# A change to a kernel

A Trainium2 kernel in raw Bass. Each change is traced through the code before it is run; then its result is given, and at the end why.

## The inputs

From the reference program:

~~~python
D_MODEL = 1024
BATCH = 1
SEQ = 256
DEPTH = 2
CHUNK = 64
D_MIX = 1024
RWKV_HEADS = 6
RWKV_HEAD_DIM = 64
RWKV_WIDTH = 384
DECAY_LORA = 64
ICLR_LORA = 64
GATE_LORA = 128
RWKV_IN = 1408
RWKV_GN_EPS = 64e-5
S5_GROUPS = 16
S5_GROUP_CH = 16
S5_WIDTH = 256
S5_STATE = 64
S5_MIN_STEP = 1e-3
S5_MAX_STEP = 1e-1
ATTN_HEADS = 6
ATTN_HEAD_DIM = 64
ATTN_WIDTH = 384
LEFT_CHUNKS = 8
BAND_CHUNKS = 9
BAND = 576
MAX_REL = 128
N_IN = 2816
D_FF = 2816
N_EXPERTS = 8
TOP_K = 2
N_DENSE_LAYERS = (DEPTH + 1) // 2
N_MOE_LAYERS = DEPTH // 2
RMS_EPS = 1e-6
kernel_name = 'hybrid_chunk_streaming_block'
~~~

The reference program's inputs, by name, type and shape:

~~~text
x: float32 [1, 256, 1024]
norm_mix_pre: float32 [2, 1024]
norm_mix_post: float32 [2, 1024]
norm_ffn_pre: float32 [2, 1024]
norm_ffn_post: float32 [2, 1024]
w_in: float32 [2, 1024, 2816]
w_out: float32 [2, 1024, 1024]
rwkv_mu: float32 [2, 1408]
rwkv_w0: float32 [2, 384]
rwkv_w_up: float32 [2, 64, 384]
rwkv_a0: float32 [2, 384]
rwkv_a_up: float32 [2, 64, 384]
rwkv_g_up: float32 [2, 128, 384]
rwkv_k_k: float32 [2, 384]
rwkv_k_a: float32 [2, 384]
rwkv_r_k: float32 [2, 6, 64]
rwkv_ln_w: float32 [2, 384]
rwkv_ln_b: float32 [2, 384]
s5_a_re: float32 [2, 16, 64]
s5_a_im: float32 [2, 16, 64]
s5_log_step: float32 [2, 16]
s5_b_re: float32 [2, 16, 64, 16]
s5_b_im: float32 [2, 16, 64, 16]
s5_c_re: float32 [2, 16, 16, 64]
s5_c_im: float32 [2, 16, 16, 64]
s5_d: float32 [2, 16, 16]
s5_w_glu: float32 [2, 256, 256]
s5_b_glu: float32 [2, 256]
s5_norm: float32 [2, 256]
attn_rel_bias: float32 [2, 6, 257]
attn_norm: float32 [2, 384]
ffn_w_gate: float32 [1, 1024, 2816]
ffn_w_up: float32 [1, 1024, 2816]
ffn_w_down: float32 [1, 2816, 1024]
moe_router: float32 [1, 1024, 8]
moe_w_gate: float32 [1, 8, 1024, 2816]
moe_w_up: float32 [1, 8, 1024, 2816]
moe_w_down: float32 [1, 8, 2816, 1024]
~~~

## The kernel

This version passes the check below. Parts that the changes do not touch are left out, as marked.

~~~python
from contextlib import ExitStack
import numpy as np
import concourse.bass as bass
from concourse import mybir
F32 = mybir.dt.float32
F32R = mybir.dt.float32r
ALU = mybir.AluOpType
ACT = mybir.ActivationFunctionType
AX = mybir.AxisListType
P = 128
D = 1024
S = 256
NT = S // P
KD = D // P
LAYERS = 2
EXPERTS = 8
MORE = 3
COLUMNS = EXPERTS + MORE + 1
F = 2816
FC = 256
CHUNKS = F // FC
WIN = 2816
WT = WIN // P
UNIT = 2048
UNITS = 7
USES = []
# ... lines 27 to 29 left out
NUSES = len(USES)
SPLIT_PLACE = [0, 1, 2, 3] * 6 + [0, 1, 2] * 3
AHEAD = 3
assert NUSES == len(SPLIT_PLACE) == 33
EPS = 1e-6
GN_EPS = 64e-5
NEG_HALF_EXP = -0.6065306597126334
TWO_PI = 6.283185307179586
TWO_PI_HI = 6.28125
TWO_PI_LO = TWO_PI - TWO_PI_HI
ROUND = 12582912.0
GELU_C = 0.7978845608028654
COLS = {}
# ... lines 43 to 48 left out
NCOL = _at
LEVELS = 7
CONST = {}
# ... lines 52 to 56 left out
NCONST = _at
def constants():
    i = np.arange(P)
    s, t = i[:, None], i[None, :]
    strict, incl = (s < t), (s <= t)
    level = [((s // (2 * m)) == (t // (2 * m))) & (s % (2 * m) < m) & (t % (2 * m) >= m)
             for m in (1 << np.arange(LEVELS))]
    scan = np.ones((P, S))
    scan[:, ::P] = 0
    parts = [np.eye(P), np.ones((P, P)), (s // 64) == (t // 64), strict, incl, *level, scan,
             np.broadcast_to(i, (P, P))]
    return np.concatenate([np.asarray(a, np.float32) for a in parts], axis=1)
ARENA = {}
def _place(start, items):
    at = start
    for name, n in items:
        ARENA[name] = (at, n)
        at += n
    return at
RING_END = UNITS * UNIT
# ... lines 77 to 80 left out
SCRATCH = _end
# ... lines 82 to 84 left out
MIX_END = SCRATCH + 18432
assert _end <= MIX_END
ARENA_END = _place(MIX_END, [("natural", 2304), ("bonus", 768), ("g", 768)])
# ... lines 88 to 102 left out
SMALL = {}
# ... lines 104 to 112 left out
    def __init__(self):
        self.at = {}
        self.per = {}
        self.final = False
class Engine:
    def __init__(self, name, sems, steps):
        self.name, self.sems, self.steps = name, sems, steps
        self.count, self.part, self.i, self.start = 0, "before", None, 0
    def step(self, name=None):
        self.count += 1
        if name is not None:
            self.steps.at[name] = (self.name, self.count, self.part)
        return self.sems[self.name], 1
    def enter(self, i):
        self.part, self.i, self.start = "loop", i, self.count
    def leave(self, total):
        self.steps.per[self.name] = self.count - self.start
        self.part, self.i, self.count = "after", total, self.start
    def value(self, engine, value, part, back=0):
        if part != "before":
            value = value + self.steps.per.get(engine, 1) * (self.i - back)
        return self.sems[engine], value
    def last(self):
        part = self.part
        if part != "before" and self.count == self.start:
            part = "loop"
        return self.value(self.name, self.count, part)
    def at(self, name, back=0):
        if name not in self.steps.at and self.steps.final:
            raise KeyError(name)
        engine, value, part = self.steps.at.get(name, ("pe", 1 << 12, "before"))
        return self.value(engine, value, part, back)
def build(nc, steps, io):
    ctx = ExitStack()
    with ctx:
        arena = ctx.enter_context(nc.sbuf_tensor("arena", [P, SCRATCH], F32))
        with nc.sbuf_tensor("scratch", [P, ARENA_END - SCRATCH], F32) as scratch:
            pass
        split = ctx.enter_context(nc.sbuf_tensor("split", [P, 4, 2, UNIT], F32R))
        hTr = ctx.enter_context(nc.sbuf_tensor("hTr", [P, 2, KD, S], F32R))
        actTr = ctx.enter_context(nc.sbuf_tensor("actTr", [P, 2, 2, 2, P], F32R))
        ps = ctx.enter_context(nc.psum_tensor("ps", [P, 8, 512], F32))
        sems = {n: ctx.enter_context(nc.semaphore(f"{n}_done")) for n in ("pe", "act", "dve", "pool")}
        unit_filled = [ctx.enter_context(nc.semaphore(f"unit_filled{i}")) for i in range(UNITS)]
        x_loaded = ctx.enter_context(nc.semaphore("x_loaded"))
        const_loaded = ctx.enter_context(nc.semaphore("const_loaded"))
        params_loaded = ctx.enter_context(nc.semaphore("params_loaded"))
        bias_loaded = ctx.enter_context(nc.semaphore("bias_loaded"))
        gain_loaded = ctx.enter_context(nc.semaphore("gain_loaded"))
        router_loaded = ctx.enter_context(nc.semaphore("router_loaded"))
        out_stored = ctx.enter_context(nc.semaphore("out_stored"))
        def V(name, *dims):
            at, n = ARENA[name]
            size = int(np.prod(dims)) if dims else n
            a = arena[:, at:at + size] if at < SCRATCH else scratch[:, at - SCRATCH:at - SCRATCH + size]
            if len(dims) > 1:
                names = "abcd"[:len(dims)]
                a = a.rearrange(f"p ({' '.join(names)}) -> p {' '.join(names)}", **dict(zip(names, dims)))
            return a
        def C(name):
            at, n = CONST[name]
            return V("const")[:, at:at + n]
        def col(name, i=None):
            at, n = COLS[name]
            c = V("cols")
            return c[:, at:at + n] if i is None else c[:, at + i:at + i + 1]
        def sm(name, i=None, n=1):
            at, k = SMALL[name]
            s = V("small")
            return s[:, at:at + k] if i is None else s[:, at + i:at + i + n]
        def unit(i):
            return arena[:, i * UNIT:(i + 1) * UNIT]
        x, hT, hn = V("x", NT, D), V("hT", KD, S), V("hn", NT, D)
        ident, ones, ones_head = C("ident"), C("ones"), C("ones_head")
        E = V("E", 2, 8, S)
        pT, pm = V("pT", 11, 257), V("pm", 11, S)
        AR = V("AR", 3, NT, 2, P)
        kh, bh = V("kh", 3, S), V("bh", 3, S)
        natural = V("natural", 3, NT, 384)
        MAT = V("MAT", 12, 4, P)
# ... lines 193 to 195 left out
        def bc(a, n):
            return a.unsqueeze(2).to_broadcast([P, a.shape[1], n])
        ffn_sum, hTe, y_sb = V("ffn_sum", NT, D), V("hTe", KD, P), V("y")
        disp, gated, gatedT = V("disp", NT, P), V("gated", NT, P), V("gatedT", NT, P)
# ... lines 200 to 204 left out
        for L in range(LAYERS):
# ... lines 206 to 209 left out
        number = {u: k for k, u in enumerate(statics)}
        def place(kind, L, g):
            return number[(kind, L, g)] % UNITS
        def filled(kind, L, g):
            k = number[(kind, L, g)]
            return unit_filled[k % UNITS], 16 * (k // UNITS + 1)
        def filled_of_pass(k, i):
            per_pass = len(range(k % UNITS, NUSES, UNITS))
            return unit_filled[k % UNITS], 16 * (len(statics) // UNITS + k // UNITS + 1) + i * (16 * per_pass)
        def before(k, places):
            same = [q for q in range(NUSES) if places[q] == places[k]]
            earlier = [q for q in same if q < k]
            return (earlier[-1], 0) if earlier else (same[-1], 1)
        turn_before = {USES.index((max(j - 1, 0), 2)) if j else USES.index((2, 0)): j for j in range(CHUNKS)}
        LAST_GATE_UP = USES.index((CHUNKS - 1, 1))
        GATHER = 5
        ring_place = [k % UNITS for k in range(NUSES)]
        @block.sync
        def _(sp):
            en = Engine("sp", sems, steps)
            sp.dma_start(V("x", NT, D), io["x"].rearrange("(n p) d -> p n d", p=P)).then_inc(x_loaded, 16)
            sp.dma_start(V("const"), io["const"]).then_inc(const_loaded, 16)
            def params(L):
                for k, name in enumerate(["cols", "b_blk", "c_blk", "w_glu", "lora", "g_up"]):
                    sp.dma_start(V(name), io[name][L]).then_inc(params_loaded, 16)
            params(0)
            sp.dma_start(V("router"), io["router"]).then_inc(router_loaded, 16)
            for k, (kind, L, g) in enumerate(statics):
                if (kind, L, g) == ("win", 1, 0):
                    sp.wait_ge(*en.at("0 ffn hT low 7"))
                    sp.wait_ge(*en.at("0 mix used params"))
                    params(1)
                if (kind, L, g) == ("ffn", 0, UNITS):
                    sp.wait_ge(*en.at("0 mix post gained"))
                    sp.dma_start(V("ffn_gain"), io["ffn_post"][0:1].to_broadcast([P, D])).then_inc(gain_loaded, 16)
                if k >= UNITS:
                    sp.wait_ge(*en.at("%s %d %d read" % statics[k - UNITS]))
                source = {"win": io["w_in"][L], "wout": io["w_out"][L], "ffn": io["ffn"]}[kind]
                sp.dma_start(unit(k % UNITS), source[g]).then_inc(unit_filled[k % UNITS], 16)
                if (kind, g) == ("wout", KD // 2 - 1):
                    sp.wait_ge(*en.at(f"{L} s5 scratch free"))
                    sp.dma_start(V("bias"), io["bias"][L]).then_inc(bias_loaded, 16)
                    sp.dma_start(V("mix_gain"), io["mix_post"][L:L + 1].to_broadcast([P, D])).then_inc(gain_loaded, 16)
            for k in range(UNITS):
                sp.wait_ge(*en.at("%s %d %d read" % statics[len(statics) - UNITS + k]))
                sp.dma_start(unit(k), io["moe"][k]).then_inc(unit_filled[k], 16)
            sp.wait_ge(*en.at("logits psum"))
            sp.dma_start(V("ffn_gain"), io["ffn_post"][1:2].to_broadcast([P, D])).then_inc(gain_loaded, 16)
            sp.wait_ge(*en.at("passes"))
            total = sp.value_load(passes[:, 16:17], min_val=EXPERTS, max_val=EXPERTS + MORE)
            def rest(expert):
                for k in range(UNITS, NUSES):
                    sp.wait_ge(*en.at(f"moe split {k - UNITS}", back=1))
                    sp.dma_start(unit(k % UNITS), io["moe"][expert * NUSES + k]).then_inc(unit_filled[k % UNITS], 16)
            with sp.Fori(1, total) as i:
                en.enter(i)
                rest(sp.value_load(passes[:, bass.ds(i - 1, 1)], min_val=0, max_val=EXPERTS - 1))
                expert = sp.value_load(passes[:, bass.ds(i, 1)], min_val=0, max_val=EXPERTS - 1)
                for k in range(UNITS):
                    sp.wait_ge(*en.at(f"moe split {before(k, ring_place)[0]}", back=1))
                    sp.dma_start(unit(k), io["moe"][expert * NUSES + k]).then_inc(unit_filled[k], 16)
            en.leave(total)
            rest(sp.value_load(passes[:, bass.ds(total - 1, 1)], min_val=0, max_val=EXPERTS - 1))
            sp.wait_ge(*en.at("final"))
            sp.dma_start(io["out"].rearrange("(n p) d -> p n d", p=P), x).then_inc(out_stored, 16)
            sp.wait_ge(out_stored, 16)
        @block.tensor
        def _(t):
            pe = Engine("pe", sems, steps)
            def mm(out, lhsT, rhs, start=True, stop=True, **kw):
                return nc.tensor.matmul(out, lhsT, rhs, start=start, stop=stop, **kw)
            reader = {}
            def take(banks, by):
                for b in banks:
                    for r in reader.get(b, ()):
                        t.wait_ge(*pe.at(r))
                    reader[b] = (by,) if isinstance(by, str) else tuple(by)
            def hidden(L, which):
                for c in range(KD):
                    take([c], f"{L} {which} hT low {c}" if (L, which) == (0, "ffn") else f"{L} {which} hT {c}")
                    for n in range(NT):
                        t.wait_ge(*pe.at(f"{L} {which} hn {n}"))
                        last = nc.tensor.transpose(ps[:, c, n * P:(n + 1) * P], hn[:, n, c * P:(c + 1) * P], ident)
                    last.then_inc(*pe.step(f"{L} {which} hT psum {c}"))
            def ffn(tag, tiles, after=lambda i: None):
                parts, loop = CHUNKS * tiles, pe.part == "loop"
                k = 0
                def same(p):
                    return (p - 2, 0) if p >= 2 else (parts - 1 - (parts - 1 - p) % 2, 1)
                for i in range(CHUNKS + 2):
                    for half in range(2 if i < CHUNKS else 0):
                        t.wait_ge(*pe.at(f"{tag} split {k}"))
                        w = split[:, SPLIT_PLACE[k], :, :].rearrange("p a (c m) -> p a c m", c=4)
                        for n in range(tiles):
                            p = i * tiles + n
                            if half == 0 and (p >= 2 or loop):
                                q, back = same(p)
                                t.wait_ge(*pe.at(f"{tag} act {q}", back=back))
                            for c in range(4):
                                for a, b in ((0, 0), (0, 1), (1, 0)):
                                    last = mm(ps[:, p % 2, :], hTr[:, a, 4 * half + c, n * P:(n + 1) * P], w[:, b, c, :],
                                              start=(half == 0 and c == 0 and (a, b) == (0, 0)),
                                              stop=(half == 1 and c == 3 and (a, b) == (1, 0)), skip_group_check=True)
                            last.then_inc(*pe.step(f"{tag} gate_up {p}" if half else None))
                        steps.at[f"{tag} used {k}"] = ("pe", pe.count, pe.part)
                        k += 1
                    after(i)
                    for n in range(tiles if 1 <= i <= CHUNKS else 0):
                        p = (i - 1) * tiles + n
                        t.wait_ge(*pe.at(f"{tag} act {p}"))
                        if p >= 2 or loop:
                            q, back = same(p)
                            t.wait_ge(*pe.at(f"{tag} actT {q}", back=back))
                        if loop and p < 2:
                            t.wait_ge(*pe.at("moe summed 3"))
                        for m in range(2):
                            last = nc.tensor.transpose(ps[:, 2 + p % 2, m * P:(m + 1) * P],
                                                       act_buf[:, p % 2, m * P:(m + 1) * P], ident)
                        last.then_inc(*pe.step(f"{tag} turned {p}"))
                    if i < 2:
                        continue
                    t.wait_ge(*pe.at(f"{tag} split {k}"))
                    w = split[:, SPLIT_PLACE[k], :, :].rearrange("p a (m d) -> p a m d", m=2)
                    if loop and i == 2:
                        t.wait_ge(*pe.at("moe y taken", back=1))
                    for n in range(tiles):
                        p = (i - 2) * tiles + n
                        t.wait_ge(*pe.at(f"{tag} actT {p}"))
                        for m in range(2):
                            for a, b in ((0, 0), (0, 1), (1, 0)):
                                for h in range(2):
                                    last = mm(ps[:, 4 + 2 * n + h, :], actTr[:, p % 2, a, m, :],
                                              w[:, b, m, h * 512:(h + 1) * 512],
                                              start=(i == 2 and m == 0 and (a, b) == (0, 0)),
                                              stop=(i == CHUNKS + 1 and m == 1 and (a, b) == (1, 0)),
                                              skip_group_check=True)
                        last.then_inc(*pe.step(f"{tag} down {p}"))
                    steps.at[f"{tag} used {k}"] = ("pe", pe.count, pe.part)
                    k += 1
            def gather(tag):
                for b in range(2):
                    for c in range(4 * b, 4 * b + 4):
                        for n in range(NT):
                            last = mm(ps[:, 6 + b, (c % 4) * P:(c % 4 + 1) * P], hn[:, n, c * P:(c + 1) * P],
                                      disp[:, n, :], start=(n == 0), stop=(n == NT - 1))
                    last.then_inc(*pe.step(f"{tag} gathered {b}"))
            def experts():
                t.wait_ge(*pe.at("disp built"))
                gather("first")
                t.wait_ge(*pe.at("first hT low"))
                t.wait_ge(*pe.at("banks cleared"))
                total = t.value_load(passes[:, 16:17], min_val=EXPERTS, max_val=EXPERTS + MORE)
                with t.Fori(0, total) as i:
                    pe.enter(i)
                    t.wait_ge(*pe.at("moe hT low", back=1))
                    def after(i):
                        if i == 0:
                            t.wait_ge(*pe.at("moe summed 3"))
                            for n in range(NT):
                                last = nc.tensor.transpose(ps[:, 6, n * P:(n + 1) * P], gated[:, n, :], ident)
                            last.then_inc(*pe.step("moe gated turned"))
                        if i == GATHER:
                            t.wait_ge(*pe.at("moe disp built"))
                            t.wait_ge(*pe.at("moe gatedT"))
                            gather("moe")
                    ffn("moe", 1, after)
                    t.wait_ge(*pe.at("moe y taken"))
                    t.wait_ge(*pe.at("moe hTe 1"))
                    for q in range(4):
                        n, h = q // 2, q % 2
                        mm(ps[:, (6, 7, 2, 3)[q], :], gatedT[:, n, :], y_sb[:, h * 512:(h + 1) * 512]
                           ).then_inc(*pe.step(f"moe scattered {q}"))
                pe.leave(total)
            def win_tile(L, f):
                return unit(place("win", L, f // 2))[:, (f % 2) * D:(f % 2 + 1) * D].rearrange("p (c m) -> p c m", c=KD)
            t.wait_ge(const_loaded, 16)
            for L in range(LAYERS):
                hidden(L, "mix")
                t.wait_ge(params_loaded, 96 * (L + 1))
                for f in range(19):
                    if f % 2 == 0:
                        t.wait_ge(*filled("win", L, f // 2))
                    if f == 0:
                        for c in range(KD):
                            t.wait_ge(*pe.at(f"{L} mix hT {c}"))
                    take([f % 8], f"{L} proj {f}")
                    w = win_tile(L, f)
# ... lines 397 to 473 left out
                for n in range(NT):
# ... lines 475 to 484 left out
                    PT = V("PT", 3, 4, P)
# ... lines 486 to 533 left out
                def six(out_bank, lhs, rhs, step):
                    for h in range(6):
                        last = mm(ps[:, out_bank + h // 4, (h % 4) * P:(h % 4 + 1) * P], lhs(h), rhs(h),
                                  start=True, stop=True)
                    last.then_inc(*pe.step(step))
# ... lines 539 to 649 left out
        def _(a):
            act = Engine("act", sems, steps)
            fn = nc.scalar.activation
            def rms(L, which):
                if L == 0 and which == "mix":
                    a.wait_ge(x_loaded, 16)
                for n in range(NT):
                    if not (L == 0 and which == "mix"):
                        a.wait_ge(*act.at(f"{L} x ready {which} {n}"))
                    a.wait_ge(*act.last())
                    fn(V("act")[:, 0:D], x[:, n, :], ACT.Square, accum_out=sm("ss", n)).then_inc(*act.step(f"{L} {which} ss {n}"))
                a.wait_ge(*act.at(f"{L} {which} ss mean"))
                a.wait_ge(*act.last())
                fn(sm("sq"), sm("v"), ACT.Sqrt).then_inc(*act.step(f"{L} {which} root"))
                for c in range(KD):
                    a.wait_ge(*act.at(f"{L} {which} hT psum {c}"))
                    a.wait_ge(*act.last())
                    fn(hTr[:, 0, c, :] if (L, which) == (0, "ffn") else hT[:, c, :], ps[:, c, 0:S], ACT.Copy,
                                scale=col("mix_pre" if which == "mix" else "ffn_pre", c)).then_inc(*act.step(f"{L} {which} hT {c}"))
            def high(tag, k, i):
                if tag == "moe":
                    a.wait_ge(*filled_of_pass(k, i))
                    source = unit(k % UNITS)
                else:
                    a.wait_ge(*filled("ffn", 0, k))
                    source = unit(place("ffn", 0, k))
                q, back = before(k, SPLIT_PLACE)
                if back == 0 or tag == "moe":
                    a.wait_ge(*act.at(f"{tag} used {q}", back=back))
                a.wait_ge(*act.last())
                fn(split[:, SPLIT_PLACE[k], 0, :], source, ACT.Copy).then_inc(*act.step(f"{tag} high {k}"))
            def ffn(tag, tiles, i=None):
                parts, loop = CHUNKS * tiles, act.part == "loop"
                for k in range(-AHEAD, NUSES):
                    if k + AHEAD < NUSES:
                        high(tag, k + AHEAD, i)
                    if k < 0:
                        continue
                    chunk, third = USES[k]
                    for n in range(tiles if third == 1 else 0):
                        p = chunk * tiles + n
                        a.wait_ge(*act.at(f"{tag} gate_up {p}"))
                        if p >= 2:
                            a.wait_ge(*act.at(f"{tag} act {p - 2}"))
                        elif loop:
                            a.wait_ge(*act.at(f"{tag} act {parts - 1}", back=1))
                        a.wait_ge(*act.last())
                        fn(act_buf[:, 2 + p % 2, :], ps[:, p % 2, 0:FC], ACT.Silu).then_inc(*act.step(f"{tag} silu {p}"))
                    for n in range(tiles if k in turn_before else 0):
                        p = turn_before[k] * tiles + n
                        a.wait_ge(*act.at(f"{tag} turned {p}"))
                        if p >= 2:
                            a.wait_ge(*act.at(f"{tag} down {p - 2}"))
                        elif loop:
                            a.wait_ge(*act.at(f"{tag} down {parts - 1}", back=1))
                        a.wait_ge(*act.last())
                        fn(actTr[:, p % 2, 0, :, :], ps[:, 2 + p % 2, 0:2 * P].rearrange("p (a b) -> p a b", a=2),
                           ACT.Copy).then_inc(*act.step(f"{tag} actT high {p}"))
                    if loop and k == 2:
                        a.wait_ge(*act.at("moe gated turned"))
                        a.wait_ge(*act.at("moe scattered 3", back=1))
                        a.wait_ge(*act.last())
                        fn(gatedT, ps[:, 6, 0:2 * P].rearrange("p (a b) -> p a b", a=2), ACT.Copy
                           ).then_inc(*act.step("moe gatedT"))
                    if loop and k == LAST_GATE_UP + 1:
                        a.wait_ge(*act.at("moe hTe 1"))
                        a.wait_ge(*act.at(f"moe used {LAST_GATE_UP}"))
                        a.wait_ge(*act.last())
                        fn(hTr[:, 0, :, 0:P], hTe, ACT.Copy).then_inc(*act.step("moe hT high"))
            for L in range(LAYERS):
                a.wait_ge(params_loaded, 96 * (L + 1))
# ... lines 721 to 790 left out
                for n in range(NT):
# ... lines 792 to 798 left out
                    PT = V("PT", 3, 4, P)
# ... lines 800 to 830 left out
                for n in range(NT):
# ... lines 832 to 835 left out
                    a.wait_ge(*act.last())
                    fn(V("sa"), ps[:, 3, 0:384], ACT.Copy).then_inc(*act.step(f"{L} sa {n}"))
                    a.wait_ge(*act.at(f"{L} OT psum {n}"))
                    a.wait_ge(*act.last())
                    fn(V("OT", 3, NT, P)[:, :, n, :], ps[:, 6, 0:384].rearrange("p (a b) -> p a b", a=3),
                                ACT.Copy).then_inc(*act.step(f"{L} OT {n}"))
                a.wait_ge(*act.at(f"{L} centred"))
                a.wait_ge(*act.last())
                fn(V("o2"), V("o1"), ACT.Square).then_inc(*act.step(f"{L} o squared"))
                a.wait_ge(*act.at(f"{L} gn var"))
                a.wait_ge(*act.last())
                fn(V("o2"), V("o2"), ACT.Sqrt).then_inc(*act.step(f"{L} gn root"))
                for n in range(NT):
                    a.wait_ge(*act.at(f"{L} out psum {n}"))
                    a.wait_ge(*act.last())
                    fn(V("natural")[:, 0:D], ps[:, 2 * n:2 * n + 2, :].rearrange("p a b -> p (a b)"),
# ... lines 852 to 854 left out
                fn(sm("sq"), sm("v"), ACT.Sqrt).then_inc(*act.step(f"{L} post root"))
                rms(L, "ffn")
                if L == 0:
                    a.wait_ge(*act.at("0 mixing over"))
                    ffn("ffn", NT)
                else:
                    a.wait_ge(*act.at("gate in"))
# ... lines 862 to 865 left out
                    fn(sm("lg"), sm("lg"), ACT.Exp).then_inc(*act.step("lg exp"))
                    a.wait_ge(*act.at("first hTe 1"))
                    a.wait_ge(*act.last())
                    fn(hTr[:, 0, :, 0:P], hTe, ACT.Copy).then_inc(*act.step("first hT high"))
                    a.wait_ge(*act.at("passes"))
                    total = a.value_load(passes[:, 16:17], min_val=EXPERTS, max_val=EXPERTS + MORE)
                    with a.Fori(0, total) as i:
                        act.enter(i)
                        ffn("moe", 1, i)
                        a.wait_ge(*act.at(f"moe down {CHUNKS - 1}"))
                        a.wait_ge(*act.at("moe scattered 3", back=1))
                        a.wait_ge(*act.last())
                        fn(y_sb, ps[:, 4:6, :].rearrange("p a b -> p (a b)"), ACT.Copy
                           ).then_inc(*act.step("moe y taken"))
                    act.leave(total)
                a.wait_ge(*act.at(f"{L} f ready"))
# ... lines 882 to 888 left out
        def _(v):
            dve = Engine("dve", sems, steps)
            ve = nc.vector
            def tt(out, a0, a1, op, step=None):
                v.wait_ge(*dve.last())
                ve.tensor_tensor(out, a0, a1, op).then_inc(*dve.step(step))
            def ts(out, a0, s1, s2, op0, op1=None, step=None):
                v.wait_ge(*dve.last())
                (ve.tensor_scalar(out, a0, s1, s2, op0, op1) if op1 is not None
                         else ve.tensor_scalar(out, a0, s1, None, op0)).then_inc(*dve.step(step))
            def stt(out, a0, s, a1, op0, op1, step=None):
                v.wait_ge(*dve.last())
                ve.scalar_tensor_tensor(out=out, in0=a0, scalar=s, in1=a1, op0=op0, op1=op1).then_inc(*dve.step(step))
            def rstd(L, what, ssname, rootname, width, n=None):
                for s in ssname:
                    v.wait_ge(*dve.at(s))
                s = (lambda k: sm(k)) if n is None else (lambda k: sm(k, n))
                ts(s("v"), s("ss"), 1.0 / width, EPS, ALU.mult, ALU.add, what)
                v.wait_ge(*dve.at(rootname))
                v.wait_ge(*dve.last())
                ve.reciprocal(s("rstd"), s("sq")).then_inc(*dve.step())
            def normed(L, which):
                rstd(L, f"{L} {which} ss mean", [f"{L} {which} ss {n}" for n in range(NT)], f"{L} {which} root", D)
                for n in range(NT):
                    ts(hn[:, n, :], x[:, n, :], sm("rstd", n), None, ALU.mult, None, f"{L} {which} hn {n}")
# ... lines 914 to 956 left out
                tt(cb[:, 0], s2, s1, ALU.subtract)
                tt(s1, cb[:, 1], bc(fr, 32), ALU.mult)
                stt(cb[:, 1], s1, -1.0, s0, ALU.mult, ALU.subtract, f"{L} c scaled")
            def ffn(tag, tiles, at_use):
                parts, loop = CHUNKS * tiles, dve.part == "loop"
                for k in range(-AHEAD, NUSES):
                    if k + AHEAD < NUSES:
                        u = k + AHEAD
                        source = unit(u % UNITS if loop else place("ffn", 0, u))
                        v.wait_ge(*dve.at(f"{tag} high {u}"))
                        tt(split[:, SPLIT_PLACE[u], 1, :], source, split[:, SPLIT_PLACE[u], 0, :], ALU.subtract,
                           f"{tag} split {u}")
                        steps.at[f"{tag} 0 {u} read"] = ("dve", dve.count, dve.part)
                    if k < 0:
                        continue
                    chunk, third = USES[k]
                    for n in range(tiles if third == 1 else 0):
                        p = chunk * tiles + n
                        v.wait_ge(*dve.at(f"{tag} silu {p}"))
                        if p >= 2:
                            v.wait_ge(*dve.at(f"{tag} turned {p - 2}"))
                        elif loop:
                            v.wait_ge(*dve.at(f"{tag} turned {parts - 1}", back=1))
                        tt(act_buf[:, p % 2, :], act_buf[:, 2 + p % 2, :], ps[:, p % 2, FC:2 * FC], ALU.mult,
                           f"{tag} act {p}")
                    for n in range(tiles if k in turn_before else 0):
                        p = turn_before[k] * tiles + n
                        v.wait_ge(*dve.at(f"{tag} actT high {p}"))
                        tt(actTr[:, p % 2, 1, :, :], ps[:, 2 + p % 2, 0:2 * P].rearrange("p (a b) -> p a b", a=2),
                           actTr[:, p % 2, 0, :, :], ALU.subtract, f"{tag} actT {p}")
                    at_use(k)
            def dispatch(i, name):
                for n in range(NT):
                    at = slot_of[:, n, bass.ds(i, 1)] if dve.part == "loop" else slot_of[:, n, i:i + 1]
                    gate = gate_of[:, n, bass.ds(i, 1)] if dve.part == "loop" else gate_of[:, n, i:i + 1]
                    ts(disp[:, n, :], C("iota"), at, None, ALU.is_equal, None)
                    ts(gated[:, n, :], C("iota"), at, gate, ALU.is_equal, ALU.mult, name)
            def gathered(tag):
                for b in range(2):
                    v.wait_ge(*dve.at(f"{tag} gathered {b}"))
                    tt(hTe[:, 4 * b:4 * b + 4, :], ps[:, 6 + b, :].rearrange("p (c t) -> p c t", c=4),
                       bc(col("ffn_pre")[:, 4 * b:4 * b + 4], P), ALU.mult, f"{tag} hTe {b}")
# ... lines 999 to 1071 left out
            def hT_low(name):
                v.wait_ge(*dve.at(f"{name} hT high"))
                tt(hTr[:, 1, :, 0:P], hTe, hTr[:, 0, :, 0:P], ALU.subtract, f"{name} hT low")
            def summed():
                for q in range(4):
                    n, h = q // 2, q % 2
                    v.wait_ge(*dve.at(f"moe scattered {q}", back=1))
                    part = ffn_sum[:, n, h * 512:(h + 1) * 512]
                    tt(part, part, ps[:, (6, 7, 2, 3)[q], :], ALU.add, f"moe summed {q}" if dve.part == "loop" else None)
            def experts():
                v.wait_ge(*dve.last())
                ve.memset(V("ffn_sum"), 0.0).then_inc(*dve.step())
                dispatch(0, "disp built")
                gathered("first")
                hT_low("first")
                for c in (2, 3, 6, 7):
                    v.wait_ge(*dve.at(f"1 ffn hT {c}"))
                    v.wait_ge(*dve.last())
                    ve.memset(ps[:, c, :], 0.0).then_inc(*dve.step("banks cleared"))
                total = v.value_load(passes[:, 16:17], min_val=EXPERTS, max_val=EXPERTS + MORE)
                with v.Fori(0, total) as i:
                    dve.enter(i)
                    def at_use(k):
                        if k == 0:
                            summed()
                        if k == 3:
                            v.wait_ge(*dve.at("moe gated turned"))
                            dispatch(i + 1, "moe disp built")
                        if USES[k] == (GATHER - 2, 2):
                            gathered("moe")
                        if k == LAST_GATE_UP + 1:
                            hT_low("moe")
                    ffn("moe", 1, at_use)
                dve.leave(total)
                summed()
            for L in range(LAYERS):
                normed(L, "mix")
                v.wait_ge(params_loaded, 96 * (L + 1))
# ... lines 1110 to 1303 left out
                tt(hT[:, 0:3, :].rearrange("p a b -> p (a b)"), o1, V("g"), ALU.mult, f"{L} mixed rwkv")
                steps.at[f"{L} mixing over"] = ("dve", dve.count, dve.part)
                steps.at[f"{L} mix used params"] = ("dve", dve.count, dve.part)
                rstd(L, f"{L} post ss mean", [f"{L} post square {n}" for n in range(NT)], f"{L} post root", D)
                v.wait_ge(gain_loaded, 16 + 32 * L)
                tmp = V("natural")[:, 0:D]
                for n in range(NT):
# ... lines 1311 to 1317 left out
                if L == 0:
                    for c in range(KD):
                        v.wait_ge(*dve.at(f"0 ffn hT {c}"))
                        stt(hTr[:, 1, c, :], ps[:, c, 0:S], col("ffn_pre", c), hTr[:, 0, c, :], ALU.mult, ALU.subtract,
                            f"0 ffn hT low {c}")
# ... lines 1323 to 1341 left out
        def _(g):
            pool = Engine("pool", sems, steps)
            def tt(out, a0, a1, op, step=None):
                g.wait_ge(*pool.last())
                nc.gpsimd.tensor_tensor(out, a0, a1, op).then_inc(*pool.step(step))
            for L in range(LAYERS):
                g.wait_ge(*pool.at(f"{L} c scaled"))
                g.wait_ge(*pool.last())
                nc.gpsimd.memset(E[:, 0, :, 0:1], 1.0).then_inc(*pool.step())
                g.wait_ge(*pool.last())
                nc.gpsimd.memset(E[:, 1, :, 0:1], 0.0).then_inc(*pool.step())
                g.wait_ge(*pool.last())
                nc.gpsimd.tensor_copy(E[:, 0, :, 1], sm("cs", 0, 8)).then_inc(*pool.step())
                g.wait_ge(*pool.last())
                nc.gpsimd.tensor_copy(E[:, 1, :, 1], sm("sn", 0, 8)).then_inc(*pool.step(f"{L} E"))
                m = 2
                w0, w1 = V("natural")[:, 0:1016].rearrange("p (a b) -> p a b", a=8), \
                    V("natural")[:, 1024:2040].rearrange("p (a b) -> p a b", a=8)
                while m < S:
                    for first in (True, False):
                        a0, b0 = (slice(m - 1, m), 1) if first else (slice(1, m), m)
                        out = slice(m, m + 1) if first else slice(m + 1, 2 * m)
                        n = out.stop - out.start
                        br, bi = (E[:, q, :, b0:b0 + 1].to_broadcast([P, 8, n]) for q in range(2))
                        ar, ai = E[:, 0, :, a0], E[:, 1, :, a0]
                        o0, o1 = w0[:, :, 0:n], w1[:, :, 0:n]
                        tt(o0, ar, br, ALU.mult)
                        tt(o1, ai, bi, ALU.mult)
                        tt(E[:, 0, :, out], o0, o1, ALU.subtract)
                        tt(o0, ar, bi, ALU.mult)
                        tt(o1, ai, br, ALU.mult)
                        tt(E[:, 1, :, out], o0, o1, ALU.add, f"{L} E")
                    m *= 2
                for lv in range(1, LEVELS):
                    for n in range(NT):
                        g.wait_ge(*pool.at(f"{L} Pm psum {lv - 1} {n}"))
                        if lv == 1:
                            g.wait_ge(*pool.at(f"{L} T 0 {n}"))
                        level = C("level")[:, lv * P:(lv + 1) * P].unsqueeze(1).to_broadcast([P, 6, P])
                        tt(Am[:, n], MAT[:, n * 6:n * 6 + 6, 0, :], level, ALU.mult, f"{L} Am {lv} {n}")
def kernel(**inputs):
    import concourse.bacc as _bacc
    from concourse.bass_utils import run_bass_kernel_spmd as _run
    L = LAYERS
    i = {k: np.asarray(v) for k, v in inputs.items()}
    def tiles(a, n):
        return a.reshape(L, n, P).transpose(0, 2, 1)
    def groups(a):
        return a.reshape(L, 8, P).transpose(0, 2, 1)
# ... lines 1391 to 1408 left out
    def ffn(gate, up, down):
        n = gate.shape[0]
        gu = np.stack([gate.reshape(n, KD, P, CHUNKS, FC), up.reshape(n, KD, P, CHUNKS, FC)], axis=4)
        gu = gu.transpose(0, 3, 2, 1, 4, 5).reshape(n, CHUNKS, P, KD * 512)
        dn = down.reshape(n, CHUNKS, 2, P, D).transpose(0, 1, 3, 2, 4).reshape(n, CHUNKS, P, 2 * D)
        chunks = np.concatenate([gu, dn], axis=3).reshape(n, CHUNKS, P, 3, UNIT).transpose(0, 1, 3, 2, 4)
        chunks = chunks.reshape(n, NUSES, P, UNIT)[:, [3 * c + third for c, third in USES]]
        return chunks.reshape(n * NUSES, P, UNIT)
# ... lines 1417 to 1436 left out
    steps = Steps()
    for _ in range(2):
        nc = _bacc.Bacc("TRN2", target_bir_lowering=False, num_devices=1)
        io = {k: nc.dram_tensor(f"in_{k}", a.shape, mybir.dt.from_np(a.dtype), kind="ExternalInput").ap()
              for k, a in arrays.items()}
        io["out"] = nc.dram_tensor("out_0", (S, D), F32, kind="ExternalOutput").ap()
        build(nc, steps, io)
        steps.final = True
# ... lines 1445 to 1447 left out
~~~

## The check

Each version is built for the chip and then run in the instruction-level simulator with its race detector on. The run must end, and the outputs must be finite and agree with the reference within bounds. A version can fail by a data race, a semaphore race, a deadlock, NaN or inf, wrong values, a read of memory that it has not written, or a refusal by the build. The simulator fills memory that was never written with NaN and refuses most reads of bytes that still belong to an earlier tile. The race detector takes semaphore waits and drains, with what follows from them, as order. Queue order serves between TensorE's matmuls and transposes, except in the row-tile case below; on another engine it does not order a compute instruction's write after an earlier compute instruction's read, whatever the distance. It also counts as data races, when nothing orders them, two engines on one PSUM bank and 32-partition quadrant, reads included; two matmuls from different row tiles of one tiling mode into one bank and quadrant; and two Pool instructions in which different Q7 cores both read or both write the same 16 partitions, the cores being counted from each operand's start partition. A wait on an engine's compute instruction covers its earlier compute instructions. Most reads of SBUF or PSUM bytes last written under another tensor's name are refused, padding included.

## Change 1, to the kernel above

~~~diff
--- before.py
+++ after.py
@@ -222,7 +222,10 @@
             return (earlier[-1], 0) if earlier else (same[-1], 1)
         turn_before = {USES.index((max(j - 1, 0), 2)) if j else USES.index((2, 0)): j for j in range(CHUNKS)}
         LAST_GATE_UP = USES.index((CHUNKS - 1, 1))
-        GATHER = 5
+        TURN_GATED, GATHER = 2, 5
+        GATED_TURNED = USES.index((TURN_GATED + 1, 0))
+        def silu_first(k):
+            return SPLIT_PLACE[(k + AHEAD) % NUSES] == SPLIT_PLACE[k]
         ring_place = [k % UNITS for k in range(NUSES)]
         @block.sync
         def _(sp):
@@ -256,10 +259,11 @@
             sp.wait_ge(*en.at("logits psum"))
             sp.dma_start(V("ffn_gain"), io["ffn_post"][1:2].to_broadcast([P, D])).then_inc(gain_loaded, 16)
             sp.wait_ge(*en.at("passes"))
+            sp.wait_ge(*en.at(f"first split {AHEAD - 1}"))
             total = sp.value_load(passes[:, 16:17], min_val=EXPERTS, max_val=EXPERTS + MORE)
             def rest(expert):
                 for k in range(UNITS, NUSES):
-                    sp.wait_ge(*en.at(f"moe split {k - UNITS}", back=1))
+                    sp.wait_ge(*en.at(f"moe split {k - UNITS}", back=2 if k - UNITS < AHEAD else 1))
                     sp.dma_start(unit(k % UNITS), io["moe"][expert * NUSES + k]).then_inc(unit_filled[k % UNITS], 16)
             with sp.Fori(1, total) as i:
                 en.enter(i)
@@ -270,6 +274,9 @@
                     sp.dma_start(unit(k), io["moe"][expert * NUSES + k]).then_inc(unit_filled[k], 16)
             en.leave(total)
             rest(sp.value_load(passes[:, bass.ds(total - 1, 1)], min_val=0, max_val=EXPERTS - 1))
+            for k in range(AHEAD):
+                sp.wait_ge(*en.at(f"moe split {before(k, ring_place)[0]}", back=1))
+                sp.dma_start(unit(k)[:, 0:16], io["moe"][k][:, 0:16]).then_inc(unit_filled[k], 16)
             sp.wait_ge(*en.at("final"))
             sp.dma_start(io["out"].rearrange("(n p) d -> p n d", p=P), x).then_inc(out_stored, 16)
             sp.wait_ge(out_stored, 16)
@@ -298,7 +305,7 @@
                     return (p - 2, 0) if p >= 2 else (parts - 1 - (parts - 1 - p) % 2, 1)
                 for i in range(CHUNKS + 2):
                     for half in range(2 if i < CHUNKS else 0):
-                        t.wait_ge(*pe.at(f"{tag} split {k}"))
+                        t.wait_ge(*pe.at(f"{tag} split {k}", back=1 if loop and k < AHEAD else 0))
                         w = split[:, SPLIT_PLACE[k], :, :].rearrange("p a (c m) -> p a c m", c=4)
                         for n in range(tiles):
                             p = i * tiles + n
@@ -353,17 +360,27 @@
                             last = mm(ps[:, 6 + b, (c % 4) * P:(c % 4 + 1) * P], hn[:, n, c * P:(c + 1) * P],
                                       disp[:, n, :], start=(n == 0), stop=(n == NT - 1))
                     last.then_inc(*pe.step(f"{tag} gathered {b}"))
+            def scatter(tag):
+                t.wait_ge(*pe.at("moe y taken", back=1))
+                t.wait_ge(*pe.at("moe hTe 1", back=1))
+                for q in range(4):
+                    n, h = q // 2, q % 2
+                    mm(ps[:, (6, 7, 2, 3)[q], :], gatedT[:, n, :], y_sb[:, h * 512:(h + 1) * 512]
+                       ).then_inc(*pe.step(f"{tag} scattered {q}"))
             def experts():
                 t.wait_ge(*pe.at("disp built"))
                 gather("first")
                 t.wait_ge(*pe.at("first hT low"))
-                t.wait_ge(*pe.at("banks cleared"))
+                t.wait_ge(*pe.at(f"first split {AHEAD - 1}"))
+                t.wait_ge(*pe.at("no outputs"))
                 total = t.value_load(passes[:, 16:17], min_val=EXPERTS, max_val=EXPERTS + MORE)
                 with t.Fori(0, total) as i:
                     pe.enter(i)
                     t.wait_ge(*pe.at("moe hT low", back=1))
                     def after(i):
                         if i == 0:
+                            scatter("moe")
+                        if i == TURN_GATED:
                             t.wait_ge(*pe.at("moe summed 3"))
                             for n in range(NT):
                                 last = nc.tensor.transpose(ps[:, 6, n * P:(n + 1) * P], gated[:, n, :], ident)
@@ -373,13 +390,8 @@
                             t.wait_ge(*pe.at("moe gatedT"))
                             gather("moe")
                     ffn("moe", 1, after)
-                    t.wait_ge(*pe.at("moe y taken"))
-                    t.wait_ge(*pe.at("moe hTe 1"))
-                    for q in range(4):
-                        n, h = q // 2, q % 2
-                        mm(ps[:, (6, 7, 2, 3)[q], :], gatedT[:, n, :], y_sb[:, h * 512:(h + 1) * 512]
-                           ).then_inc(*pe.step(f"moe scattered {q}"))
                 pe.leave(total)
+                scatter("last")
             def win_tile(L, f):
                 return unit(place("win", L, f // 2))[:, (f % 2) * D:(f % 2 + 1) * D].rearrange("p (c m) -> p c m", c=KD)
             t.wait_ge(const_loaded, 16)
@@ -666,26 +678,34 @@
                     a.wait_ge(*act.last())
                     fn(hTr[:, 0, c, :] if (L, which) == (0, "ffn") else hT[:, c, :], ps[:, c, 0:S], ACT.Copy,
                                 scale=col("mix_pre" if which == "mix" else "ffn_pre", c)).then_inc(*act.step(f"{L} {which} hT {c}"))
-            def high(tag, k, i):
+            def high(tag, name, k, i=None):
                 if tag == "moe":
-                    a.wait_ge(*filled_of_pass(k, i))
+                    if i is None:
+                        a.wait_ge(*filled_of_pass(k, 0))
+                    else:
+                        a.wait_ge(*filled_of_pass(k, i))
                     source = unit(k % UNITS)
                 else:
                     a.wait_ge(*filled("ffn", 0, k))
                     source = unit(place("ffn", 0, k))
                 q, back = before(k, SPLIT_PLACE)
-                if back == 0 or tag == "moe":
-                    a.wait_ge(*act.at(f"{tag} used {q}", back=back))
-                a.wait_ge(*act.last())
-                fn(split[:, SPLIT_PLACE[k], 0, :], source, ACT.Copy).then_inc(*act.step(f"{tag} high {k}"))
+                if back == 0 or act.part == "loop":
+                    a.wait_ge(*act.at(f"{tag} used {q}"))
+                a.wait_ge(*act.last())
+                fn(split[:, SPLIT_PLACE[k], 0, :], source, ACT.Copy).then_inc(
+                    *act.step(f"{name} high {k}"))
             def ffn(tag, tiles, i=None):
                 parts, loop = CHUNKS * tiles, act.part == "loop"
-                for k in range(-AHEAD, NUSES):
-                    if k + AHEAD < NUSES:
-                        high(tag, k + AHEAD, i)
-                    if k < 0:
-                        continue
+                def ahead(k):
+                    u = k + AHEAD
+                    if u < NUSES:
+                        high(tag, tag, u, i)
+                    elif loop:
+                        high(tag, tag, u - NUSES, i + 1)
+                for k in range(NUSES):
                     chunk, third = USES[k]
+                    if not silu_first(k):
+                        ahead(k)
                     for n in range(tiles if third == 1 else 0):
                         p = chunk * tiles + n
                         a.wait_ge(*act.at(f"{tag} gate_up {p}"))
@@ -695,6 +715,8 @@
                             a.wait_ge(*act.at(f"{tag} act {parts - 1}", back=1))
                         a.wait_ge(*act.last())
                         fn(act_buf[:, 2 + p % 2, :], ps[:, p % 2, 0:FC], ACT.Silu).then_inc(*act.step(f"{tag} silu {p}"))
+                    if silu_first(k):
+                        ahead(k)
                     for n in range(tiles if k in turn_before else 0):
                         p = turn_before[k] * tiles + n
                         a.wait_ge(*act.at(f"{tag} turned {p}"))
@@ -705,9 +727,9 @@
                         a.wait_ge(*act.last())
                         fn(actTr[:, p % 2, 0, :, :], ps[:, 2 + p % 2, 0:2 * P].rearrange("p (a b) -> p a b", a=2),
                            ACT.Copy).then_inc(*act.step(f"{tag} actT high {p}"))
-                    if loop and k == 2:
+                    if loop and k == GATED_TURNED:
                         a.wait_ge(*act.at("moe gated turned"))
-                        a.wait_ge(*act.at("moe scattered 3", back=1))
+                        a.wait_ge(*act.at("moe scattered 3"))
                         a.wait_ge(*act.last())
                         fn(gatedT, ps[:, 6, 0:2 * P].rearrange("p (a b) -> p a b", a=2), ACT.Copy
                            ).then_inc(*act.step("moe gatedT"))
@@ -845,6 +867,9 @@
                 a.wait_ge(*act.at(f"{L} gn var"))
                 a.wait_ge(*act.last())
                 fn(V("o2"), V("o2"), ACT.Sqrt).then_inc(*act.step(f"{L} gn root"))
+                a.wait_ge(*act.at(f"{L} mixing over"))
+                for k in range(AHEAD):
+                    high(("ffn", "moe")[L], ("ffn", "first")[L], k)
                 for n in range(NT):
                     a.wait_ge(*act.at(f"{L} out psum {n}"))
                     a.wait_ge(*act.last())
@@ -855,7 +880,6 @@
                 fn(sm("sq"), sm("v"), ACT.Sqrt).then_inc(*act.step(f"{L} post root"))
                 rms(L, "ffn")
                 if L == 0:
-                    a.wait_ge(*act.at("0 mixing over"))
                     ffn("ffn", NT)
                 else:
                     a.wait_ge(*act.at("gate in"))
@@ -873,7 +897,7 @@
                         act.enter(i)
                         ffn("moe", 1, i)
                         a.wait_ge(*act.at(f"moe down {CHUNKS - 1}"))
-                        a.wait_ge(*act.at("moe scattered 3", back=1))
+                        a.wait_ge(*act.at("moe scattered 3"))
                         a.wait_ge(*act.last())
                         fn(y_sb, ps[:, 4:6, :].rearrange("p a b -> p (a b)"), ACT.Copy
                            ).then_inc(*act.step("moe y taken"))
@@ -957,19 +981,22 @@
                 tt(cb[:, 0], s2, s1, ALU.subtract)
                 tt(s1, cb[:, 1], bc(fr, 32), ALU.mult)
                 stt(cb[:, 1], s1, -1.0, s0, ALU.mult, ALU.subtract, f"{L} c scaled")
+            def low(tag, name, k):
+                source = unit(place("ffn", 0, k) if tag == "ffn" else k % UNITS)
+                v.wait_ge(*dve.at(f"{name} high {k}"))
+                tt(split[:, SPLIT_PLACE[k], 1, :], source, split[:, SPLIT_PLACE[k], 0, :], ALU.subtract,
+                   f"{name} split {k}")
+                steps.at[f"{tag} 0 {k} read"] = ("dve", dve.count, dve.part)
             def ffn(tag, tiles, at_use):
                 parts, loop = CHUNKS * tiles, dve.part == "loop"
-                for k in range(-AHEAD, NUSES):
-                    if k + AHEAD < NUSES:
-                        u = k + AHEAD
-                        source = unit(u % UNITS if loop else place("ffn", 0, u))
-                        v.wait_ge(*dve.at(f"{tag} high {u}"))
-                        tt(split[:, SPLIT_PLACE[u], 1, :], source, split[:, SPLIT_PLACE[u], 0, :], ALU.subtract,
-                           f"{tag} split {u}")
-                        steps.at[f"{tag} 0 {u} read"] = ("dve", dve.count, dve.part)
-                    if k < 0:
-                        continue
+                def ahead(k):
+                    u = k + AHEAD
+                    if u < NUSES or loop:
+                        low(tag, tag, u % NUSES)
+                for k in range(NUSES):
                     chunk, third = USES[k]
+                    if not silu_first(k):
+                        ahead(k)
                     for n in range(tiles if third == 1 else 0):
                         p = chunk * tiles + n
                         v.wait_ge(*dve.at(f"{tag} silu {p}"))
@@ -979,6 +1006,8 @@
                             v.wait_ge(*dve.at(f"{tag} turned {parts - 1}", back=1))
                         tt(act_buf[:, p % 2, :], act_buf[:, 2 + p % 2, :], ps[:, p % 2, FC:2 * FC], ALU.mult,
                            f"{tag} act {p}")
+                    if silu_first(k):
+                        ahead(k)
                     for n in range(tiles if k in turn_before else 0):
                         p = turn_before[k] * tiles + n
                         v.wait_ge(*dve.at(f"{tag} actT high {p}"))
@@ -1072,29 +1101,29 @@
             def hT_low(name):
                 v.wait_ge(*dve.at(f"{name} hT high"))
                 tt(hTr[:, 1, :, 0:P], hTe, hTr[:, 0, :, 0:P], ALU.subtract, f"{name} hT low")
-            def summed():
+            def summed(tag):
                 for q in range(4):
                     n, h = q // 2, q % 2
-                    v.wait_ge(*dve.at(f"moe scattered {q}", back=1))
+                    v.wait_ge(*dve.at(f"{tag} scattered {q}"))
                     part = ffn_sum[:, n, h * 512:(h + 1) * 512]
-                    tt(part, part, ps[:, (6, 7, 2, 3)[q], :], ALU.add, f"moe summed {q}" if dve.part == "loop" else None)
+                    tt(part, part, ps[:, (6, 7, 2, 3)[q], :], ALU.add, f"{tag} summed {q}")
             def experts():
                 v.wait_ge(*dve.last())
                 ve.memset(V("ffn_sum"), 0.0).then_inc(*dve.step())
                 dispatch(0, "disp built")
                 gathered("first")
                 hT_low("first")
-                for c in (2, 3, 6, 7):
-                    v.wait_ge(*dve.at(f"1 ffn hT {c}"))
-                    v.wait_ge(*dve.last())
-                    ve.memset(ps[:, c, :], 0.0).then_inc(*dve.step("banks cleared"))
+                v.wait_ge(*dve.last())
+                ve.memset(V("y"), 0.0).then_inc(*dve.step())
+                v.wait_ge(*dve.last())
+                ve.memset(V("gatedT"), 0.0).then_inc(*dve.step("no outputs"))
                 total = v.value_load(passes[:, 16:17], min_val=EXPERTS, max_val=EXPERTS + MORE)
                 with v.Fori(0, total) as i:
                     dve.enter(i)
                     def at_use(k):
-                        if k == 0:
-                            summed()
-                        if k == 3:
+                        if k == 2:
+                            summed("moe")
+                        if k == GATED_TURNED:
                             v.wait_ge(*dve.at("moe gated turned"))
                             dispatch(i + 1, "moe disp built")
                         if USES[k] == (GATHER - 2, 2):
@@ -1103,7 +1132,7 @@
                             hT_low("moe")
                     ffn("moe", 1, at_use)
                 dve.leave(total)
-                summed()
+                summed("last")
             for L in range(LAYERS):
                 normed(L, "mix")
                 v.wait_ge(params_loaded, 96 * (L + 1))
@@ -1304,6 +1333,8 @@
                 tt(hT[:, 0:3, :].rearrange("p a b -> p (a b)"), o1, V("g"), ALU.mult, f"{L} mixed rwkv")
                 steps.at[f"{L} mixing over"] = ("dve", dve.count, dve.part)
                 steps.at[f"{L} mix used params"] = ("dve", dve.count, dve.part)
+                for k in range(AHEAD):
+                    low(("ffn", "moe")[L], ("ffn", "first")[L], k)
                 rstd(L, f"{L} post ss mean", [f"{L} post square {n}" for n in range(NT)], f"{L} post root", D)
                 v.wait_ge(gain_loaded, 16 + 32 * L)
                 tmp = V("natural")[:, 0:D]
~~~

### Trace

1. The diff, hunk by hunk.
   - Constants: `TURN_GATED`, `GATED_TURNED` and `silu_first` are added.
   - Sync: a wait on `first split 2`, `back=2` for three ring fills, and three 16-column tail fills on `unit_filled0..2`.
   - PE: `split k` waits take `back=1` for k < 3 in the loop. The scatter moves to `after(0)` (banks 6, 7, 2, 3), a final `last` scatter is added, and the gated transpose moves to i = 2 (bank 6).
   - ACT: `high` gets a name and a new `used` wait. `ahead` runs across passes, the silu order changes for some k, the `gatedT` copy moves, and the first three highs move ahead of the waits on `out psum`.
   - DVE: `low` replaces the inline subtraction and `ahead` wraps. `summed(tag)` runs at k = 2, and memsets of `y` and `gatedT` replace the bank clears. The first three lows follow `mixing over`.

2. The order of USES. Its lines are left out, but the PE loop consumes (0,0),(0,1); (1,0),(1,1); (2,0),(2,1),(0,2); (3,0),(3,1),(1,2); and so on. That is k = 0,1; 2,3; 4,5,6; 7,8,9, with 30 = (8,2), 31 = (9,2), 32 = (10,2), for a total of 33, which agrees with NUSES. `GATED_TURNED` is then 7.

3. Split places. `SPLIT_PLACE` is [0,1,2,3] six times (k = 0..23) and then [0,1,2] three times (k = 24..32). Place 0 holds 0,4,...,20,24,27,30. Place 3 holds 3,7,11,15,19,23 only. `silu_first(k)` is true for k = 24..29, and by the modulo for 30, 31, 32 (u = 0, 1, 2). It is false for k = 0, since place 3 differs from place 0.

4. Sync counts. Does `back=2` match the pass? `moe split 0..2` are now recorded at the end of a pass, for the next one. In trip i, `rest` fills for pass i-1, whose uses 0..2 were split in pass i-2, so `back=2` is right. At i = 1 the value is at or below DVE's count on entering the loop, and the real first read is covered by `first split 2`. After the loop `self.i` is total, and `back=2` names pass total-2, also right.

5. Tail fills. In the last pass ACT wants `filled_of_pass(0..2, total)`. The three DMAs wait `moe split 28, 29, 30` of pass total-1 and add the 16 that is missing. Columns past 16 keep old finite data and are never used in a product. This closes.

6. The early highs in layer 0. `high("ffn","ffn",0..2)` waits `filled("ffn",0,k)`. Sync reaches those fills after win units 8..10 of layer 0 are read, and before its wait on `0 mix post gained` at use 7. No cycle. For these uses `back` is 1 and the part is "before", so no `used` wait is made; no earlier use read those places.

7. The early highs in layer 1. As places of `split`, 0..2 were last read by PE in layer 0's ffn. ACT first waits `1 mixing over`, a DVE step that follows layer 1 PE work, so the reads are behind it. `filled_of_pass(k, 0)` is 16*10, which is the first moe fill. Closed.

8. Layer 0 ffn with the new order. At k = 24 = (6,2), ACT's `high 27` waits `used 24`, which needs actT of chunk 6, made at k = 21. At k = 26 = (9,1), silu comes first and then `high 29` waits `used 26`, which is gate_up work needing no later ACT step. At k = 27, chunk 7's actT came at k = 24. These make progress. Use 3 has back = 1 and part "before", so it makes no wait. Layer 0 gets through.

9. PE entering the moe loop. The waits are `first hT low`, `first split 2` and `no outputs`, all posted by DVE before its own loop. In pass 0, `split 0` and `split 1` with `back=1` are values at or below DVE's count at entry. PE runs uses 0 and 1, and scatters zeros (y and gatedT are memset). It then runs use 2 on `split 2` with `back=1`. Use 3 is not below AHEAD, so PE waits `moe split 3` of this pass.

10. Who produces `moe split 3` in pass 0? DVE's `ahead(0)` calls `low("moe","moe",3)`, which waits `moe high 3`. ACT's first action in the pass is `ahead(0)`: u = 3, `high("moe","moe",3,i)`. After `filled_of_pass(3, i)` it runs
   `q, back = before(k, SPLIT_PLACE)`
   `if back == 0 or act.part == "loop": a.wait_ge(*act.at(f"{tag} used {q}"))`.
   With k = 3, `same` is [3,7,11,15,19,23] and `earlier` is empty, so the result is (23, 1). The part is "loop", so a wait is made, now without `back=back`. Its value is PE's count at use 23 plus per * i: use 23 of the current pass.

11. Is zero back right for any wrapped use? For u = 33, 34, 35 (uses 0, 1, 2 of the next pass), issued inside pass i, `before` gives (30,1), (31,1), (32,1). Pass i is the pass meant, so zero is right there. Use 3 is the exception: it is issued inside its own pass, and its last reader, use 23, belongs to the pass before. The old line subtracted one pass for it; the new one does not.

12. Can use 23 of pass 0 be reached? Use 23 = (8,1) comes after PE's use 3. Use 3 waits `moe split 3`, DVE waits `moe high 3`, and ACT waits PE's count at use 23. PE's earlier increments do not help, because the count is monotone and stops at use 2's work and whatever precedes use 3. After `after(0)`, `gate_up 0` and the scatters, PE posts at most the un-named step of use 2. The count at use 23 includes eight further gate_up steps, and turned and down steps besides. No other engine increments `pe_done`. This closes a cycle of three.

13. Does the second build pass change this? `steps.at["moe used 23"]` is then the final PE count, so the wait is concrete. The build has no cycle check shown for raw semaphores, and the cycle appears when the run enters pass 0.

14. The rest, briefly. `summed("moe")` at k = 2 waits scatters done in `after(0)`, before the turn that reuses bank 2. Bank 6 is free for the gated transpose after `moe summed 3`. The `y` and `gatedT` arena places are left out, so aliasing of the new memsets with layer 1 data cannot be formed. `gatedT` is copied at k = 7, after PE's i = 2 transposes, and before `gather("moe")` at i = 5.

15. Weighing. The cycle of step 12 holds on every schedule in the first moe pass. The only open matter ahead of it is the hidden placement of `y` and `gatedT`, whose memsets come just before the loop, and nothing printed makes them wrong. The forecast is that the run stops with ACT on `moe used 23`, DVE on `moe high 3` and PE on `moe split 3`.

Verdict before the run: it deadlocks (chance of passing: 3 in 100).

### Result

The version deadlocked.

~~~text
DeadlockException: Deadlock detected!
simulate(): machine quiescent with 29 timeline(s) still parked — deadlock:
  core 0 I-4083: parked on SemWait { wait: SyncWait { sync_type: semaphore, id: 102, ant_name: Some("dve_done"), wait_mode: sem_ge_reg, wait_value: None, wait_reg: Some("PE_tmp_4080") }, receive_overhead_ns: 29 }
  core 0 I-8965: parked on SemWait { wait: SyncWait { sync_type: semaphore, id: 96, ant_name: Some("barrier_Pool_Activation_PE_DVE_SP_gather"), wait_mode: sem_ge_imm, wait_value: Some(4), wait_reg: None }, receive_overhead_ns: 8 }
  core 0 I-8975: parked on SemWait { wait: SyncWait { sync_type: semaphore, id: 102, ant_name: Some("dve_done"), wait_mode: sem_ge_reg, wait_value: None, wait_reg: Some("SP_tmp_283") }, receive_overhead_ns: 0 }
  core 0 I-9048: parked on SemWait { wait: SyncWait { sync_type: semaphore, id: 100, ant_name: Some("pe_done"), wait_mode: sem_ge_reg, wait_value: None, wait_reg: Some("Activation_tmp_5727") }, receive_ov
~~~

## Trying a fix

Steps 10 to 12 found it. The cut message parks Activation on `pe_done` (likely `moe used 23`) and PE and SP on `dve_done`; DVE's line is not shown. Use 3 must ask for the previous pass, while wrapped uses 0 to 2 keep zero back.

~~~diff
--- before.py
+++ after.py
@@ -691,5 +691,5 @@
                 q, back = before(k, SPLIT_PLACE)
                 if back == 0 or act.part == "loop":
-                    a.wait_ge(*act.at(f"{tag} used {q}"))
+                    a.wait_ge(*act.at(f"{tag} used {q}", back=back if k >= AHEAD else 0))
                 a.wait_ge(*act.last())
                 fn(split[:, SPLIT_PLACE[k], 0, :], source, ACT.Copy).then_inc(
~~~

In pass 0 the wait for `used 23` falls at or below PE's count on entry, so use 3 can be split; later it names the last reader of place 3. Uses 0 to 2, issued one pass early, still wait for uses 30 to 32 of the current pass. The end-of-pass order makes progress when counted through. The main risk is the unprinted placement of `y` and `gatedT`, now cleared before the loop, followed by a race the deadlock hid. Chance of passing: 85 in 100.

The patched version passed the check.

The run confirms that the patched version gets through every pass with right values; it was not run on a chip. The patch cures the fault and gives up nothing of the change: only use 3 gets its one-pass distance back, and the wrapped copies of uses 0 to 2 stay early. The risk from the unprinted places of `y` and `gatedT` did not show. The hunks were not run singly.

## Why change 1 failed

The deciding rule is in the code: `Engine.value` adds `per * (self.i - back)`, so a wait without `back` names the current pass. Before the change, `high` passed the `back` that `before` returned, which was right because every use was issued in its own pass. Zero suits only a predecessor in the issuing pass. These are real semaphore waits, so a chip would hang too (not run).

The trace in hindsight. The trace's verdict was right. Steps 10 to 12 decided it, and the recount agrees: use 3 is the only use with back = 1 that is issued inside its own pass, and use 23 is (8, 1), with `gate_up 1` to `gate_up 8` still to come when PE stops before use 3.

Step 13 is false if its "final PE count" means the count at the end: `moe used 23` is PE's count just after `gate_up 8`. The tensor block records it before the ACT block asks for it, so the first build already has it.

Step 6 rests on the left-out order of `statics`, and step 7's 16*10 on its left-out length. Step 14 left open the arena places of `y` and `gatedT`; the patched version keeps those memsets, so its run settles that doubt for the simulator.

To carry over. When a software pipeline is carried across loop passes, check for each use which pass issues it and which pass holds its predecessor. The first use of a buffer place that is still issued in its own pass needs the previous pass's count, while the wrapped uses need the current one.
